# A change to a kernel

A Trainium2 kernel in raw Bass. Each change is traced through the code before it is run; then its result is given, and at the end why.

## The inputs

From the reference program:

~~~python
D_MODEL = 1024
BATCH = 1
SEQ = 256
DEPTH = 4
CHUNK = 64
QBLOCK = 128
ROPE_THETA = 10000.0
EPS = 1e-6
N_MIXERS = 3
N_A = (DEPTH + 2) // 3
N_B = (DEPTH + 1) // 3
N_C = DEPTH // 3
A_WIDTH = D_MODEL
CONV_WIDTH = 3
B_HEADS = 16
B_HEAD_DIM = 64
B_WIDTH = B_HEADS * B_HEAD_DIM
IDX_HEADS = 8
IDX_DIM = 64
IDX_ROPE_DIM = 32
TOPK_MAX = 256
B_IN_COLS = 4 * B_WIDTH + IDX_HEADS * IDX_DIM + IDX_DIM + IDX_HEADS
C_HEADS = 16
C_Q_LORA = 384
C_KV_LORA = 256
C_NOPE = 64
C_ROPE = 32
C_V = 64
C_QK = C_NOPE + C_ROPE
C_WIDTH = C_HEADS * C_V
C_IN_COLS = C_Q_LORA + C_KV_LORA + C_ROPE + C_WIDTH
DEPTH_2 = 2
N_MIXERS_2 = 2
EXPAND = 2
D_INNER = EXPAND * D_MODEL
POOL_WINDOWS = (2, 4, 8, 16)
N_POOL_GROUPS = len(POOL_WINDOWS)
POOL_GROUP_DIM = D_INNER // N_POOL_GROUPS
SB_HEADS = 16
SB_QK_DIM = 64
SB_V_DIM = D_INNER // SB_HEADS
SB_QK_WIDTH = SB_HEADS * SB_QK_DIM
Q_BLOCK = 128
RMS_EPS = 1e-6
N_POOL_LAYERS = (DEPTH_2 + 1) // 2
N_SB_LAYERS = DEPTH_2 // 2
def setup_inputs(seed=0):
    out = dict(first_inputs(seed))
    for name, value in second_inputs(seed + 1).items():
        if name != "x":
            out[name + "_2"] = value
    return out
def setup_inputs(seed=0):
    import zlib
    import numpy as np
    out = dict(_drawn_inputs(seed))
    spreads = {}
    factors = {'b_norm': 2.781,
     'b_q_norm': 8.0,
     'b_k_norm': 8.0,
     'c_norm': 8.0,
     'c_q_lat_norm': 8.0,
     'c_kv_lat_norm': 8.0,
     'c_q_norm': 8.0,
     'c_k_norm': 8.0,
     'norm_g_2': 4.042,
     'pool_scale_2': 7.192,
     'norm_f_2': 2.712}
    for name, (base, spread) in spreads.items():
        noise = np.random.default_rng([zlib.crc32(name.encode()), seed]).standard_normal(out[name].shape)
        drawn = base * np.exp(spread * noise) if base else spread * noise
        out[name] = __import__('jax').numpy.asarray(drawn.astype(out[name].dtype))
    for name, factor in factors.items():
        out[name] = (out[name] * factor).astype(out[name].dtype)
    return out
~~~

## The kernel

This version passes the check below. Parts that the changes do not touch are left out, as marked.

~~~python
from contextlib import ExitStack
import numpy as np
import concourse.bass as bass
from concourse import mybir
F32 = mybir.dt.float32
F32R = mybir.dt.float32r
I32 = mybir.dt.int32
ACT = mybir.ActivationFunctionType
ALU = mybir.AluOpType
ds = bass.ds
P = 128
D = 1024
T = 256
NK = D // P
NT = T // P
SLOT = 4096
EPS = 1e-6
NEG = -1.0e30
HIDDEN = -1.0e38
TAKEN = -3.0e38
TOPK = 64
HEADS = 16
W384 = 384
# ... lines 24 to 26 left out
A0, B0, C0, A1, P0, S0, END = 0, 10, 22, 32, 42, 58, 74
# ... lines 28 to 48 left out
        self.eng, self.sem, self.n, self.reg, self.per = eng, sem, 0, None, 0
# ... lines 50 to 59 left out
def build(nc, a, out):
    ctx = ExitStack()
    with ctx:
# ... lines 63 to 65 left out
        def put(name, shape, dt=F32):
# ... lines 67 to 70 left out
        raw = [put(f"raw{i}", [P, SLOT]) for i in range(2)]
        whi = [put(f"whi{i}", [P, SLOT], F32R) for i in range(2)]
        wlo = [put(f"wlo{i}", [P, SLOT], F32R) for i in range(2)]
        xT = put("xT", [P, NK, T])
        xh_at = base[0]
        xh, xl = put("xh", [P, NK, T], F32R), put("xl", [P, NK, T], F32R)
# ... lines 77 to 97 left out
        score = at("score", [P, W384], F32, arena_at + 37 * tile_bytes)
# ... lines 99 to 124 left out
        pick = put("pick", [P, W384])
        r = put("r", [P, T])
        r2 = put("r2", [P, T])
        rT = put("rT", [P, 8])
# ... lines 129 to 141 left out
        acc = ctx.enter_context(nc.psum_tensor("acc", [P, 4, 512], F32))
        aux = ctx.enter_context(nc.psum_tensor("aux", [P, 4, 512], F32))
        sems = {}
        def sem(name):
            if name not in sems:
                sems[name] = ctx.enter_context(nc.semaphore(name))
            return sems[name]
        landed = [sem("landed0"), sem("landed1")]
        hi_ready, lo_ready = sem("hi_ready"), sem("lo_ready")
        unit_done = sem("unit_done")
# ... lines 152 to 176 left out
        def q_signal(e):
            return (("q_psum", 1), ("q_psum", 2), ("q_psum", 3), ("unit_done", C0 + 5),
                    ("q_psum", 4), ("unit_done", C0 + 6), ("q_psum", 5), ("unit_done", C0 + 7))[e]
        def k_square(e):
            return arena[:, 44 + e % 4, :]
        def turn_bank(i):
            if i < 12:
                return (aux[:, 0, :], aux[:, 1, :], acc[:, 2, :], acc[:, 3, :])[i % 4]
            return (acc[:, 1, :], acc[:, 2, :], acc[:, 3, :], acc[:, 1, :])[i - 12]
        def turn_out(i):
            t = 16 + 2 * i if i < 8 else 2 * (i - 8)
            return arena[0:96, t:t + 2, :], (G_CK if i < 8 else G_CQ)
        def heads96(bank):
            return bank[0:96, :].rearrange("p (n t) -> p n t", n=2)
# ... lines 191 to 197 stand in the diff
            return (acc[:, t, 0:512], acc[:, 2 + t, 0:T], aux[:, 2 + t, 0:T])[piece]
        FINAL = (slice(0, 512), slice(512, 768), slice(768, 1024))
        def aux_tile(n):
            return aux[:, n // 2, (n % 2) * T:(n % 2) * T + T]
# ... lines 202 to 224 left out
        def free_slot(eng, u):
            eng.wait_ge(lo_ready, 2 * u - 2)
        @block.sync
        def _(sp):
            def load(u, pieces):
                if u >= 2:
                    free_slot(sp, u)
                for dst, src in pieces:
                    sp.dma_start(dst, src).then_inc(landed[u % 2], 16)
# ... lines 234 to 245 left out
            def conv_layer(u0, j):
# ... lines 247 to 255 left out
                def step(b, f, guard):
                    dst = slot(b, 8, 512)
                    if guard is not None:
                        sp.wait_ge(lo_ready, guard)
                    for s in range(4):
                        sp.dma_start(dst[:, :, s * P:s * P + P], src[s][:, :, ds(f * P, P)])\
                            .then_inc(landed[b], 16)
# ... lines 263 to 313 left out
            sp.wait_ge(unit_done, S0 + 12)
# ... lines 315 to 321 left out
        def _(act):
# ... lines 323 to 345 left out
            def first_quarter(u, q):
                c = slice(1024 * q, 1024 * q + 1024)
                act.wait_ge(sem(f"first_in{q}" if u == 0 else f"second_in{q}"), 32)
                A(whi[u][:, c], raw[u][:, c], ACT.Copy).then_inc(sem("first_hi") if q % 2 == 0 else hi_ready, 1)
            def split_half(b, lo, hi, third=False):
                A(whi[b][:, lo:hi], (raw_third if third else raw[b])[:, lo:hi], ACT.Copy).then_inc(hi_ready, 1)
            def split_quarter(u, q):
                if q == 0:
                    act.wait_ge(landed[u % 2], 64 * (u // 2))
                    act.wait_ge(unit_done, u - 1)
                c = half_cut(u)[1] // 4
                ins = A(whi[u % 2][:, c * q:c * q + c], raw[u % 2][:, c * q:c * q + c], ACT.Copy)
                if q % 2:
                    ins.then_inc(hi_ready, 1)
            def split(u, part=(0, 1)):
                cut, end = half_cut(u)
                if 0 in part:
                    act.wait_ge(landed[u % 2], 64 * (u // 2))
                    if u >= 2:
                        act.wait_ge(unit_done, u - 1)
                    split_half(u % 2, 0, cut)
                if 1 in part:
                    split_half(u % 2, cut, end)
# ... lines 369 to 380 left out
            def root(m, log=False):
                act.wait_ge(sem("ms_ready"), m + 1)
                if log:
                    me.link(A(rT[:, 2:4], rT[:, 0:2], ACT.Ln))
                    A(rT[:, 4:6], rT[:, 2:4], ACT.Exp, scale=-0.5).then_inc(sem("sd_ready"), 1)
                    return
                A(rT[:, 2:4], rT[:, 0:2], ACT.Sqrt).then_inc(sem("sd_ready"), 1)
            def y_high(count, dst, src):
                act.wait_ge(sem("y_ready"), count)
                A(dst, src, ACT.Copy).then_inc(sem("yh_ready"), 1)
            y_count = [0]
            def conv_layer(u0, m):
                cgS, zr, sz, yA = (arena[:, n, :] for n in (10, 12, 14, 17))
                def step(b, i, j, u):
                    act.wait_ge(unit_done, u + 1)
                    A(cgS, acc_tile(b, 1), ACT.Copy).then_inc(sem("cg_ready"), 1)
                    act.wait_ge(landed[b], i * 64 + 64 * (u0 // 2 + 1))
# ... lines 398 to 403 left out
                    A(yh[:, ds(j, 1), :], yA, ACT.Copy).then_inc(sem("yh_ready"), 1)
# ... lines 405 to 415 left out
                first_quarter(1, q)
            act.wait_ge(sem("angle_ready"), 2)
            for s in range(2):
                A(trig[:, s, :, :], work[:, 2 + s, 0:96].rearrange("p (t c) -> p t c", t=NT), ACT.Sin)\
# ... lines 420 to 429 stand in the diff
                    if j >= 4:
                        act.wait_ge(sem("turned"), j - 3)
                    A(raw_slot(j), acc[:, 2 * (TOKEN_UNITS[e] % 2) + j % 2, :], ACT.Copy, scale=rT[:, 4 + j % 2:5 + j % 2])\
                        .then_inc(sem("tok_raw"), 1)
            def token_squares(e):
                for j in (2 * e, 2 * e + 1):
                    act.wait_ge(sem("tok_raw"), j + 1)
                    if j >= 4:
                        act.wait_ge(sem("square_used"), j - 3)
                    A(square_slot(j), raw_slot(j), ACT.Square).then_inc(sem("tok_square"), 1)
            def token_out(e):
                for j in (2 * e, 2 * e + 1):
                    act.wait_ge(sem("turned"), j + 1)
                    t0, t = TOKEN_TILES[e], j % 2
                    A(arena[:, t0:t0 + 4, t * P:t * P + P], turned_bank(j).rearrange("p (n t) -> p n t", n=4), ACT.Copy)\
                        .then_inc(sem("tok_out"), 1)
            def half_root(g):
# ... lines 447 to 456 stand in the diff
            act.wait_ge(sem("ki_row"), 1)
            for t in range(NT):
                A(kis[:, t, 0:64], acc[:, 3, 72 * t:72 * t + 64], ACT.Copy, scale=rT[:, 4 + t:5 + t])
# ... lines 460 to 504 stand in the diff
            silu(24, 4, 1)
            def softmax_heads(layer):
                nc.scalar.preload_act_table_set("natural_log_exp_and_others")
                h0 = HEADS * layer
                y_count[0] += 8
# ... lines 510 to 517 stand in the diff
                        A(L[:, 0:P], L[:, 0:P], ACT.Exp, bias=st[:, 0:1], scale=nf[:, i:i + 1], accum_out=st[:, 2:3])\
                            .then_inc(sem("exp_ready"), 1)
                        A(L[:, P:W384], L[:, P:W384], ACT.Exp, bias=st[:, 1:2], scale=nf[:, HEADS + i:HEADS + i + 1],
                          accum_out=st[:, 3:4]).then_inc(sem("exp_ready"), 1)
                    if 2 <= i <= HEADS + 1:
# ... lines 523 to 526 left out
                        A(work[:, 2 + h % 2, :], aux[:, 2 + h % 2, 0:W384], ACT.Copy)\
                            .then_inc(sem("pt_ready"), 1)
                    if layer == 0 and i in SPARSE_SPLITS:
# ... lines 530 to 547 left out
            def turn_copy(i):
                act.wait_ge(sem("head_turned"), i + 1)
                dst, gain = turn_out(i)
                A(dst, heads96(turn_bank(i)), ACT.Copy, scale=G[0:96, gain:gain + 1]).then_inc(sem("turn_out_a"), 1)
# ... lines 552 to 564 left out
            act.wait_ge(unit_done, C0 + 2)
# ... lines 566 to 573 left out
            A(lat[:, 0, 0:336], acc[:, 2, 0:336], ACT.Copy, scale=lfac[:, 2:3]).then_inc(sem("lat_a"), 1)
# ... lines 575 to 583 left out
            for c in range(4):
# ... lines 585 to 588 left out
                A(kfull[2 * (c // 2)][:, h:h + 4, 0:64], src[:, :, 0:64], ACT.Copy).then_inc(sem("k_raw_a"), 1)
# ... lines 590 to 601 left out
            for c in range(4):
# ... lines 603 to 606 left out
                A(qraw[2 * g][:, h:h + 4, :], src, ACT.Copy).then_inc(sem("q_out_a"), 1)
# ... lines 608 to 636 left out
            for i, (kind, g) in enumerate(POOL_UNITS):
# ... lines 638 to 648 left out
                if (kind, g) in (("z", 0), ("mix", 0), ("mix", 1), ("mix", 2)):
                    n = g + (kind == "mix")
                    act.wait_ge(sem("pooled"), n + 1)
                    A(ph[:, :, :], pad[2][:, :, 16:16 + T], ACT.Copy).then_inc(sem("ph_ready"), 1)
# ... lines 653 to 700 left out
            act.wait_ge(sem("rt_ready"), 7)
# ... lines 702 to 708 left out
        def _(dve):
            me = Chain(dve, sem("dve_chain"))
            V = nc.vector
            TT, TS, STT = V.tensor_tensor, V.tensor_scalar, V.scalar_tensor_tensor
            def split_half(b, lo, hi, third=False):
                TT(wlo[b][:, lo:hi], (raw_third if third else raw[b])[:, lo:hi], whi[b][:, lo:hi].bitcast(F32),
                   ALU.subtract).then_inc(lo_ready, 1)
            def first_quarter(u, q):
# ... lines 717 to 719 left out
                else:
                    dve.wait_ge(hi_ready, 2 * u + q // 2 + 1)
                TT(wlo[u][:, c], raw[u][:, c], whi[u][:, c].bitcast(F32), ALU.subtract)\
                    .then_inc(sem("first_lo") if q % 2 == 0 else lo_ready, 1)
            def split_quarter(u, q):
                if q % 2 == 0:
                    dve.wait_ge(hi_ready, 2 * u + 1 + q // 2)
# ... lines 727 to 729 left out
                if q % 2:
                    ins.then_inc(lo_ready, 1)
            def split(u, part=(0, 1)):
                cut, end = half_cut(u)
                if 0 in part:
                    dve.wait_ge(hi_ready, 2 * u + 1)
                    split_half(u % 2, 0, cut)
                if 1 in part:
                    dve.wait_ge(hi_ready, 2 * u + 2)
                    split_half(u % 2, cut, end)
            def renorm(m, gain):
                for c in range(5):
                    if c < 4:
# ... lines 743 to 746 left out
                        elif m:
                            dve.wait_ge(unit_done, (A0, B0, C0, A1, P0, S0, END)[m])
# ... lines 749 to 753 left out
                        else:
                            TT(dst, src, dst, ALU.add).then_inc(sem("x_ready"), 1)
                    if c and gain is not None:
                        dve.wait_ge(sem("x_ready"), 4 * m + c)
                        for n in (2 * c - 2, 2 * c - 1):
                            dve.wait_ge(sem("xh_ready"), 8 * m + n + 1)
                            STT(xl[:, n, :], xT[:, n, :], G[:, gain + n:gain + n + 1], xh[:, n, :].bitcast(F32),
                                ALU.mult, ALU.subtract).then_inc(sem("xl_ready"), 1)
                    if m == 0 and c:
                        first_quarter(0, c - 1)
            def token_squares(m):
                dve.wait_ge(sem("sq_ready"), 2 * m + 2)
                me.link(TT(arena[:, 0:4, :], arena[:, 0:4, :], arena[:, 4:8, :], ALU.add))
                me.link(TT(arena[:, 0:2, :], arena[:, 0:2, :], arena[:, 2:4, :], ALU.add))
                TT(arena[:, 0, :], arena[:, 0, :], arena[:, 1, :], ALU.add).then_inc(sem("sq_sum"), 1)
            def newton(x, ms, t):
                me.link(TT(t, x, x, ALU.mult))
                me.link(STT(t, t, -0.5, ms, ALU.mult, ALU.mult))
                return STT(x, t, 1.5, x, ALU.add, ALU.mult)
            def factor(m, square=False, spread=True, log=False):
                dve.wait_ge(sem("ssq_done"), m + 1)
                TS(rT[:, 0:2], aux[:, 0, 0:2], 1.0 / D, EPS, ALU.mult, ALU.add).then_inc(sem("ms_ready"), 1)
                dve.wait_ge(sem("ms_ready"), m + 1)
                dve.wait_ge(sem("sd_ready"), m + 1)
                if not log:
                    me.link(V.reciprocal(rT[:, 4:6], rT[:, 2:4]))
                newton(rT[:, 4:6], rT[:, 0:2], rT[:, 6:8]).then_inc(sem("rt_ready"), 1)
                if spread:
                    spread_copy(m, square)
# ... lines 783 to 790 left out
            def take(u, t, name, scale=None, s=None, space=acc):
                dve.wait_ge(unit_done, u + 1)
# ... lines 793 to 806 left out
            V.tensor_copy(G[:, 16:G_COLS], aux[:, 2, 16:G_COLS]).then_inc(sem("g_ready"), 1)
            dve.wait_ge(sem("g_ready"), 1)
            factor(0, square=True)
            def conv_layer(u0, j2, k):
# ... lines 811 to 814 left out
                def step(b, j, u):
                    dve.wait_ge(unit_done, u + 1)
# ... lines 817 to 820 left out
                    dve.wait_ge(hi_ready, u * 2 + 5)
# ... lines 822 to 826 left out
                    me.link(STT(c1, upad[:, 0:T], col(w0, j), c1, ALU.mult, ALU.add))
                    dve.wait_ge(hi_ready, u * 2 + 6)
# ... lines 829 to 835 left out
                    for b in range(2):
                        step(b, i * 2 + b, i * 2 + (u0 + b))
                me.leave(3)
            conv_layer(A0, 0, 0)
# ... lines 840 to 847 stand in the diff
                    t, n = j % 2, 16 if e == 0 else 32
                    dve.wait_ge(sem("tok_raw"), j + 1)
                    if j >= 2:
                        dve.wait_ge(sem("tok_done"), j - 1)
                    raw, turn = by_head(raw_slot(j)), by_head(turn_slot(j))
                    sin = idx_tab[:, 1, t, :] if e == 0 else qk_tab[:, 1 - e % 2, 1, t, :]
                    TT(turn[:, :, 0:n], raw[:, :, n:2 * n], over_heads(sin[:, 0:n]), ALU.mult)
                    TT(turn[:, :, n:2 * n], raw[:, :, 0:n], over_heads(sin[:, n:2 * n]), ALU.mult)\
                        .then_inc(sem("tok_turn"), 1)
            def token_sums(e):
                for j in (2 * e, 2 * e + 1):
                    c = HEADS * (j % 2) + 8 * (e // 3)
                    dve.wait_ge(sem("tok_square"), j - 1)
                    V.tensor_reduce(hf[:, 0, 1 - e % 2, c:c + 8], by_head(square_slot(j)), mybir.AxisListType.X, ALU.add)\
                        .then_inc(sem("square_used"), 1)
            def half_mean(g):
                dve.wait_ge(sem("square_used"), 4 * g + 4)
                TS(half_heads(0, g), half_heads(0, g), 1 / 64, EPS, ALU.mult, ALU.add).then_inc(sem("hmB_ready"), 1)
            def half_factor(g):
                dve.wait_ge(sem("hrB_ready"), g + 1)
                me.link(newton(half_heads(1, g), half_heads(0, g), half_heads(2, g)))
                q = fqB.rearrange("p (t g h) -> p t g h", t=NT, g=2)[:, :, g, :]
                nq = nf[:, :].rearrange("p (t g h) -> p t g h", t=NT, g=2)[:, :, g, :]
                me.link(TS(q, q, 64 ** -0.5, None, ALU.mult))
                TS(nq, q, -1.0, None, ALU.mult).then_inc(sem("hfB_ready"), 1)
            split(B0 + 2, (1,))
            token_turn(0)
# ... lines 875 to 877 left out
            me.link(TS(wi[:, :, :], wi[:, :, :], float(8 ** -0.5 * 64 ** -0.5), None, ALU.mult))
            TT(ki_b[:, :, 0:16], kis[:, :, 16:32], idx_tab[:, 1, :, 0:16], ALU.mult)
            me.link(TT(ki_b[:, :, 16:32], kis[:, :, 0:16], idx_tab[:, 1, :, 16:32], ALU.mult))
            me.link(TT(kis[:, :, 0:32], kis[:, :, 0:32], idx_tab[:, 0, :, :], ALU.mult))
# ... lines 882 to 893 stand in the diff
                    if h == 0:
                        ins = TS(score[:, lo:hi], src[:, lo:hi], w, None, ALU.mult)
                    else:
                        ins = STT(score[:, lo:hi], src[:, lo:hi], w, score[:, lo:hi], ALU.mult, ALU.add)
                    if t == 0:
                        ins.then_inc(sem("idx_half"), 1)
                    else:
# ... lines 901 to 934 stand in the diff
                dve.wait_ge(sem("pv_done"), n)
                dve.wait_ge(sem("z_ready"), gates)
                dve.wait_ge(sem("yl_ready"), gate_n[0])
                TT(ytmp[:, :], o, arena[:, z0 + t, :], ALU.mult).then_inc(sem("y_ready"), 1)
                gate_n[0] += 1
            gate_n = [8]
            def softmax_heads(layer, bias, z0):
                h0 = HEADS * layer
                for i in range(HEADS + 4):
                    if layer == 0 and i == 10:
                        take(B0 + 9, 28, "z_raw")
                    if layer == 1 and i == 10:
# ... lines 947 to 978 left out
            dve.wait_ge(lo_ready, 2 * (B0 + 11) + 2)
# ... lines 980 to 982 left out
            def turn_copy(i):
                dve.wait_ge(sem("head_turned"), i + 1)
                dst, gain = turn_out(i)
                TS(dst, heads96(turn_bank(i)), G[0:96, gain:gain + 1], None, ALU.mult).then_inc(sem("turn_out_v"), 1)
            def latent_low(n):
                gain = G_KVL + n - 3 if n >= 3 else G_QL + n
                STT(yl[:, n, :], aux_tile(n - 3) if n >= 3 else acc_tile(1, n), G[:, gain:gain + 1],
                    yh[:, n, :].bitcast(F32), ALU.mult, ALU.subtract).then_inc(sem("latl_ready"), 1)
            split(C0 + 2, (0,))
            factor(2, spread=False, log=True)
            dve.wait_ge(sem("rt_ready"), 3)
# ... lines 994 to 1001 left out
            TS(lms[:, :], lms[:, :], EPS, None, ALU.add).then_inc(sem("lat_ms"), 1)
# ... lines 1003 to 1012 left out
            TS(lat[:, 1, 0:336], acc[:, 3, 0:336], lfac[:, 3:4], None, ALU.mult).then_inc(sem("lat_v"), 1)
# ... lines 1014 to 1023 left out
            def k_factor(g):
                dve.wait_ge(sem("k_root"), g + 1)
                newton(c_heads(1, 1, g), c_heads(0, 1, g), c_heads(2, 1, g)).then_inc(sem("k_factor"), 1)
# ... lines 1027 to 1058 left out
            for c in range(4):
# ... lines 1060 to 1072 left out
                if c % 2:
                    dve.wait_ge(sem("q_summed"), 4 * g + 4)
                    TS(c_heads(0, 0, g), c_heads(0, 0, g), 1 / 96, EPS, ALU.mult, ALU.add).then_inc(sem("q_ms"), 1)
# ... lines 1076 to 1087 left out
            dve.wait_ge(lo_ready, 2 * (C0 + 9) + 2)
# ... lines 1089 to 1099 left out
            def pool_y_low(g):
                dve.wait_ge(sem("yh_ready"), 32 + g + 1)
                rows = slice(4 * (g % 2), 4 * (g % 2) + 4)
                hi, lo = (yh, yl) if g < 2 else (y2h, y2l)
                TT(lo[:, rows, :], arena[:, 39:43, :], hi[:, rows, :].bitcast(F32), ALU.subtract)\
                    .then_inc(sem("yl_ready"), 1)
            for i, (kind, g) in enumerate(POOL_UNITS):
                dve.wait_ge(unit_done, P0 + i + 1)
# ... lines 1108 to 1150 left out
            for i in range(HEADS + 3):
                if 1 <= i <= HEADS:
# ... lines 1153 to 1155 left out
                    STT(l, work[:, h % 2, :], 0.0, l, ALU.max, ALU.add).then_inc(sem("sp_ready"), 1)
                if i < HEADS:
# ... lines 1158 to 1160 left out
                    TT(work[:, i % 2, :], aux[:, i % 2, 0:W384], mask[:, :], ALU.add).then_inc(sem("zs_ready"), 1)
# ... lines 1162 to 1195 left out
            STT(rT[:, 0:2], lss[:, 4:6], 1.0 / D, lss[:, 6:8], ALU.mult, ALU.add).then_inc(sem("ms_ready"), 1)
            weighted(2)
            dve.wait_ge(sem("ms_ready"), 7)
            dve.wait_ge(sem("sd_ready"), 7)
            newton(rT[:, 4:6], rT[:, 0:2], rT[:, 6:8]).then_inc(sem("rt_ready"), 1)
            dve.wait_ge(sem("rt_ready"), 7)
# ... lines 1202 to 1206 left out
        def _(pool):
            TT, TS = nc.gpsimd.tensor_tensor, nc.gpsimd.tensor_scalar
# ... lines 1209 to 1258 left out
            def token_squares(m):
                pool.wait_ge(sem("sq_ready"), 2 * m + 2)
                me.link(TT(arena[:, 0:4, :], arena[:, 0:4, :], arena[:, 4:8, :], ALU.add))
                me.link(TT(arena[:, 0:2, :], arena[:, 0:2, :], arena[:, 2:4, :], ALU.add))
                TT(arena[:, 0, :], arena[:, 0, :], arena[:, 1, :], ALU.add).then_inc(sem("sq_sum"), 1)
# ... lines 1264 to 1280 left out
            for half in range(2):
                c = slice(16 * half, 16 * half + 16)
                nc.gpsimd.tensor_copy(idx_tab[:, 0, :, c], cosI).then_inc(sem("tab_ready"), 1)
                TS(idx_tab[:, 1, :, c], sinI, 1.0 if half else -1.0, None, ALU.mult).then_inc(sem("tab_ready"), 1)
# ... lines 1285 to 1294 left out
            def token_rope(j):
                e, t = j // 2, j % 2
                pool.wait_ge(sem("tok_turn"), j + 1)
                raw, turn = by_head(raw_slot(j)), by_head(turn_slot(j))
                if e == 0:
                    raw, turn = raw[:, :, 0:32], turn[:, :, 0:32]
# ... lines 1301 to 1315 left out
            def y_parts(hi, lo):
                pool.wait_ge(sem("y_ready"), yl_n[0] + 1)
                nc.gpsimd.tensor_copy(hi, ytmp[:, :]).then_inc(sem("yh_ready"), 1)
                y_low(lo, ytmp[:, :], hi)
            def attention_low(u):
                for t in range(NK):
                    y_parts(yh[:, t, :], yl[:, t, :])
                    if t in (4, 5):
                        c = slice(1024 * (t - 2), 1024 * (t - 2) + 1024)
                        pool.wait_ge(hi_ready, 2 * u + 2)
                        TT(wlo[u % 2][:, c], raw[u % 2][:, c], whi[u % 2][:, c].bitcast(F32), ALU.subtract)\
                            .then_inc(lo_ready if t == 5 else sem("low_quarter"), 1)
# ... lines 1328 to 1344 left out
            for g in range(2):
                for t in range(NT):
# ... lines 1347 to 1352 left out
                    TT(q, q, qturn[:, :, :], ALU.add).then_inc(sem("q_done"), 1)
# ... lines 1354 to 1363 left out
            for g in range(4):
                pool.wait_ge(sem("xb_taken"), 2 * g + 2)
                src = 0
                for n in range(ORDER[g] + 1):
                    w, lo = 2 ** n, 2 ** (n + 1) - 1
# ... lines 1369 to 1375 left out
                TT(pad[2][:, :, mid], pad[src][:, :, mid], pad[0][:, :, mid], ALU.subtract).then_inc(sem("pooled"), 1)
                pool.wait_ge(sem("ph_ready"), g + 1)
                TT(pl[:, :, :], pad[2][:, :, mid], ph[:, :, :].bitcast(F32), ALU.subtract).then_inc(sem("pl_ready"), 1)
# ... lines 1379 to 1382 left out
            for h in range(HEADS):
                hi, lo = (yh[:, h], yl[:, h]) if h < 8 else (ySh[:, h - 8], ySl[h // 4 - 2][:, h % 4])
# ... lines 1385 to 1387 left out
        def _(pe):
# ... lines 1389 to 1397 left out
            def unit(u, tiles, h, l, before=None, k0=0, first=True, part=None):
                K, C = unit_shape(u)
                wh, wl = w_view(u, K, C)
                ka, kn = part or (0, K)
                for k in range(ka, ka + kn):
                    if u < 2 and k % 4 == 0:
                        pe.wait_ge(sem("first_lo"), 2 * u + k // 4 + 1)
                    if u < 2 and k % 4 == 2:
                        pe.wait_ge(lo_ready, 2 * u + k // 4 + 1)
                    if u >= 2 and k == 0:
                        pe.wait_ge(lo_ready, 2 * u + 1)
                    if u >= 2 and k == (K + 1) // 2:
                        pe.wait_ge(lo_ready, 2 * u + 2)
                    if before:
                        before(k)
                    for n, (o, c, m) in enumerate(tiles):
                        ins = three(o, wh[:, k, c:c + m], wl[:, k, c:c + m], h[:, k0 + k, :], l[:, k0 + k, :],
                                    first and k == 0 and n % 2 == 0)
                if ka + kn == K:
                    ins.then_inc(unit_done, 1)
            def in_tiles(s):
                return [(acc_tile(s, n), P * n, P) for n in range(4)]
# ... lines 1420 to 1426 left out
            def square_sums(m):
# ... lines 1428 to 1437 left out
                ins.then_inc(sem("ssq_done"), 1)
# ... lines 1439 to 1443 left out
            def spread(m):
                pe.wait_ge(sem("rt_ready"), m + 1)
# ... lines 1446 to 1448 left out
            def out_unit(u, k0, h, l, wait, first):
                unit(u, [(aux_tile(n), P * n, P) for n in range(NK)], h, l, wait, k0=k0, first=first)
            def last_out_unit(u, k0, h, l, before):
                wh, wl = w_view(u, 4, 1024)
                pe.wait_ge(lo_ready, 2 * u + 2)
# ... lines 1454 to 1460 left out
                ins.then_inc(unit_done, 1)
# ... lines 1462 to 1473 left out
            def transpose_parameters():
# ... lines 1475 to 1477 left out
                nc.tensor.transpose(aux[:, 2, P:P + 18], grow[0:18, 1, :], ident[0:18, 0:18]).then_inc(sem("g_psum"), 1)
# ... lines 1479 to 1481 left out
            def conv_layer(u0, m, k, y0):
                unit(u0, in_tiles(0), xh, xl, x_wait(m))
# ... lines 1484 to 1486 left out
                with pe.Fori(1, 4) as i:
                    for b in range(2):
                        pe.wait_ge(sem("acc_free"), i * 2 + (8 * k + b - 1))
                        for kt in range(8):
                            if kt in (0, 4):
                                pe.wait_ge(lo_ready, i * 4 + (2 * (u0 + b) + 1 + kt // 4))
                            for n in range(4):
                                ins = three(acc_tile(b, n), whv[b][:, kt, P * n:P * n + P],
                                            wlv[b][:, kt, P * n:P * n + P], xh[:, kt, :], xl[:, kt, :],
                                            kt == 0 and n % 2 == 0)
                        ins.then_inc(unit_done, 1)
                out_pair(u0 + 8, y0)
            conv_layer(A0, 0, 0, 0)
            def token_unit(u, before=None, part=(0, 8)):
# ... lines 1501 to 1507 stand in the diff
                    for t in range(NT):
                        tok = slice(t * P, t * P + P)
                        ins = three(acc[:, 2 * (u % 2) + t, 0:c_], xh[:, k, tok], xl[:, k, tok], wh[:, k, :],
                                    wl[:, k, :], k == 0)
                if sum(part) == 8:
                    ins.then_inc(unit_done, 1)
            def turn_tokens(e):
                for j in (2 * e, 2 * e + 1):
# ... lines 1516 to 1522 stand in the diff
            def spread_at(m, at):
                def before(k):
                    if k == at:
                        spread(m)
                return before
            token_unit(B0, x_wait(1))
            square_sums(1)
            unit(B0 + 1, [(acc[0:72, 2, 0:T], 0, 72)], xh, xl)
            def taken(name, count):
                pe.wait_ge(sem(name), count)
            def ki_rows(k):
                if k == 2:
                    spread(1)
                if k == 4:
                    taken("ki_flat", 1)
                    for t in range(NT):
# ... lines 1539 to 1551 stand in the diff
                    taken("ki_out", 1)
                    taken("tok_out", 2)
                if h >= 2:
                    pe.wait_ge(sem("idx_relu"), h - 1)
                t, rows = 32 + h // 2, slice(64 * (h % 2), 64 * (h % 2) + 64)
# ... lines 1557 to 1562 stand in the diff
                        turn_tokens(at[k])
                return before
# ... lines 1565 to 1579 stand in the diff
                    if k in (0, 4):
                        pe.wait_ge(lo_ready, 2 * u + 1 + k // 4)
                    for t in range(NT):
                        tok = slice(t * P, t * P + P)
                        ins = three(acc[:, 2 * s + t, :], xh[:, k, tok], xl[:, k, tok], wh[:, k, :],
                                    wl[:, k, :], k == 0)
                if k0 + kn == 8:
                    ins.then_inc(unit_done, 1)
# ... lines 1588 to 1600 left out
            def attention_out(u, y0, k, half):
                wh, wl = w_view(u, 4, 1024)
                if k % 2 == 0:
                    pe.wait_ge(lo_ready, 2 * u + 1 + k // 2)
# ... lines 1605 to 1609 left out
                if k == 3 and half == 1:
                    ins.then_inc(unit_done, 1)
# ... lines 1612 to 1626 left out
            def turn_heads(i):
                if 4 <= i < 12:
                    taken("turn_out_v" if i % 2 else "turn_out_a", (i - 4) // 2 + 1)
                elif i > 12:
# ... lines 1631 to 1635 left out
                        ins = nc.tensor.transpose(o[0:96, T * n + t * P:T * n + t * P + P], src[t][:, 2 * (i % 4) + n, :], ident)
                ins.then_inc(sem("head_turned"), 1)
            def paired_heads(layer, q, k, v, filler):
                h0 = HEADS * layer
                for j in range(HEADS // 2 + 2):
# ... lines 1641 to 1648 stand in the diff
                                taken("turn_out_v", 5)
                        for i in (2 * j, 2 * j + 1):
                            mm(aux[:, i % 2, 0:P], q(i)[:, 0:P], k(i)[:, 0:P], True)
                        for i in (2 * j, 2 * j + 1):
                            mm(aux[:, i % 2, P:W384], q(i)[:, P:T], k(i), True).then_inc(sem("s_psum"), 1)
                    if j >= 2:
                        t = j - 2
                        pe.wait_ge(sem("pt_ready"), h0 + 2 * t + 2)
                        if t:
                            pe.wait_ge(sem("y_ready"), 8 + 8 * layer + t)
                        if layer == 0 and t in (0, 4):
                            taken("v_ready", 2 + t // 2)
                        for n, (c, p) in enumerate(((0, slice(0, T)), (P, slice(T, W384)))):
                            for h in (2 * t, 2 * t + 1):
                                o = acc[64 * (h % 2):64 * (h % 2) + 64, 0, T * (t % 2):T * (t % 2) + T]
                                ins = mm(o[:, c:T], v[:, n, 64 * h:64 * h + 64], work[:, 2 + h % 2, p], n == 0)
                                if n:
# ... lines 1666 to 1673 stand in the diff
                            if h >= 2:
                                pe.wait_ge(sem("pt_ready"), h0 + h - 1)
                            for n in range(3):
                                ins = nc.tensor.transpose(aux[:, 2 + h % 2, n * P:n * P + P],
                                                          logit_buf(h)[0][:, n * P:n * P + P], ident)
                            ins.then_inc(sem("pt_psum"), 1)
                    filler(2 * j + 1)
            def attention_last_out(u, y0):
# ... lines 1682 to 1684 left out
                pe.wait_ge(lo_ready, 2 * u + 4)
# ... lines 1686 to 1692 left out
                ins.then_inc(unit_done, 1)
# ... lines 1694 to 1713 left out
            token_unit(C0, x_wait(2))
            token_unit(C0 + 1, sums_late)
            unit(C0 + 2, [(aux_tile(4 + n), P * n, P) for n in range(4)], xh, xl, latent_turns)
            def latent_event(e, u, n0, kn, c, width):
                wh, wl = w_view(u, *unit_shape(u))
                tok = slice(e % 2 * P, e % 2 * P + P)
                for k in range(kn):
                    if c == 0 and e % 2 == 0 and k in (0, (kn + 1) // 2):
                        pe.wait_ge(lo_ready, 2 * u + 1 + (k > 0))
# ... lines 1723 to 1775 left out
            unit(S0, in_tiles(0), xh, xl, x_wait(5))
# ... lines 1777 to 1787 left out
            def stick_out(u, kt, half):
                wh, wl = w_view(u, 4, 1024)
                if half == 0 and kt % 2 == 0:
                    pe.wait_ge(lo_ready, 2 * u + 1 + kt // 2)
                h = 4 * (u - S0 - 12) + kt
                pe.wait_ge(sem("yl_ready"), 36 + h + 1)
                hi, lo = (yh[:, h, :], yl[:, h, :]) if h < 8 else (ySh[:, h - 8, :], ySl[h // 4 - 2][:, h % 4, :])
# ... lines 1795 to 1798 left out
                if kt == 3 and half == 1:
                    ins.then_inc(unit_done, 1)
            for i in range(HEADS + 2):
                if i < HEADS and i % 2 == 0:
# ... lines 1803 to 1806 left out
                    for h in (i, i + 1):
                        mm(aux[:, h % 2, T:W384], k(h)[:, P:T], q(h)[:, P:T], True).then_inc(sem("z_psum"), 1)
                if 1 <= i <= HEADS:
# ... lines 1810 to 1816 left out
                    mm(o[:, T:W384], tri, sp[:, T:W384], False).then_inc(sem("c_psum"), 1)
# ... lines 1818 to 1837 left out
                if i >= 2:
                    h = i - 2
                    pe.wait_ge(sem("a_ready"), h + 1)
                    pe.wait_ge(sem("v_ready"), 4 + 2 * (h // 4 + 1))
# ... lines 1842 to 1847 left out
                    mm(o[:, P:T], vS[:, 1, P * h:P * h + P], w[:, T:W384], False).then_inc(sem("sb_pv"), 1)
# ... lines 1849 to 1861 left out
            pe.wait_ge(lo_ready, 2 * u + 2)
            pe.wait_ge(sem("yl_ready"), 52)
            for n in range(NK):
# ... lines 1865 to 1869 left out
                if n == NK - 1:
                    ins.then_inc(unit_done, 1)
# ... lines 1872 to 1897 left out
~~~

## The check

Each version is built for the chip and then run in the instruction-level simulator with its race detector on. The run must end, and the outputs must be finite and agree with the reference within bounds. A version can fail by a data race, a semaphore race, a deadlock, NaN or inf, wrong values, a read of memory that it has not written, or a refusal by the build. The simulator fills memory that was never written with NaN and refuses most reads of bytes that still belong to an earlier tile.

## Change 1, to the kernel above

~~~diff
--- before.py
+++ after.py
@@ -191,7 +191,7 @@
         TOKEN_UNITS = (B0, B0 + 2, B0 + 3, B0 + 4, B0 + 5)
         TOKEN_TILES = (32, 0, 8, 4, 12)
         def turned_bank(j):
-            return aux[:, 2 + j % 2, :] if j < 8 else acc[:, 1, :]
+            return aux[:, 2 + j % 2, :]
         def logit_buf(h):
             return work[:, (0, 1, 4, 5)[h % 4], :], stat[:, h % 4, :]
         def final_bank(piece, t):
@@ -420,10 +420,17 @@
                     .then_inc(sem("trig_ready"), 1)
             root(0)
             conv_layer(A0, 0)
+            nc.scalar.preload_act_table_set("natural_log_exp_and_others")
             renorm(1, G_B)
             split(B0 + 1)
-            root(1)
-            nc.scalar.preload_act_table_set("natural_log_exp_and_others")
+            def first_half(u):
+                act.wait_ge(landed[u % 2], 64 * (u // 2))
+                act.wait_ge(unit_done, u - 1)
+                for q in range(2):
+                    c = slice(1024 * q, 1024 * q + 1024)
+                    A(whi[u % 2][:, c], raw[u % 2][:, c], ACT.Copy).then_inc(hi_ready if q else sem("quarter_hi"), 1)
+            first_half(B0 + 2)
+            root(1, log=True)
             def token_raw(e):
                 act.wait_ge(unit_done, TOKEN_UNITS[e] + 1)
                 for j in (2 * e, 2 * e + 1):
@@ -447,10 +454,9 @@
                 act.wait_ge(sem("hmB_ready"), g + 1)
                 me.link(A(half_heads(1, g), half_heads(0, g), ACT.Ln))
                 A(half_heads(1, g), half_heads(1, g), ACT.Exp, scale=-0.5).then_inc(sem("hrB_ready"), 1)
-            split(B0 + 2, (0,))
+            split(B0 + 2, (1,))
             act.wait_ge(sem("rt_ready"), 2)
             token_raw(0)
-            split(B0 + 2, (1,))
             act.wait_ge(unit_done, B0 + 2)
             A(kif[:, :], acc[0:72, 2, 0:T], ACT.Copy).then_inc(sem("ki_flat"), 1)
             split(B0 + 3, (0,))
@@ -460,45 +466,47 @@
                 A(wi[:, t, :], acc[:, 3, 72 * t + 64:72 * t + 72], ACT.Copy, scale=rT[:, 4 + t:5 + t])\
                     .then_inc(sem("ki_raw"), 1)
             split(B0 + 3, (1,))
-            token_raw(1)
-            split(B0 + 4, (0,))
             act.wait_ge(sem("ki_turned"), 1)
             A(arena[:, 36, :], aux[:, 0, 0:T], ACT.Copy).then_inc(sem("ki_out"), 1)
             token_out(0)
-            token_squares(1)
-            split(B0 + 4, (1,))
-            token_raw(2)
+            token_raw(1)
             for h in range(8):
                 act.wait_ge(sem("idx_s"), h + 1)
                 if h >= 2:
                     act.wait_ge(sem("idx_used"), h - 1)
                 A(relu[h % 2][:, :], aux[:, h % 2, 0:W384], ACT.Relu).then_inc(sem("idx_relu"), 1)
                 if h == 1:
-                    split(B0 + 5, (0,))
-                if h == 3:
-                    token_squares(2)
-                if h == 5:
-                    split(B0 + 5, (1,))
+                    split(B0 + 4, (0,))
+                if h == 2:
+                    token_squares(1)
+                if h == 4:
+                    split(B0 + 4, (1,))
+            token_raw(2)
+            split(B0 + 5, (0,))
+            token_squares(2)
+            token_out(1)
+            split(B0 + 5, (1,))
             half_root(0)
             token_raw(3)
             split(B0 + 6, (0,))
             token_squares(3)
-            token_out(1)
+            token_out(2)
             split(B0 + 6, (1,))
             token_raw(4)
             split(B0 + 7, (0,))
             token_squares(4)
-            token_out(2)
             split(B0 + 7, (1,))
+            token_out(3)
             half_root(1)
-            token_out(3)
-            split(B0 + 8)
+            split(B0 + 8, (0,))
             def values(v, u, n, s):
                 act.wait_ge(unit_done, u + 1)
                 for t in range(NT):
                     A(v[:, t, 512 * n:512 * n + 512], acc[:, 2 * s + t, :], ACT.Copy,
                       scale=rT[:, 4 + t:5 + t]).then_inc(sem("v_ready"), 1)
             values(vB, B0 + 6, 0, 0)
+            split(B0 + 8, (1,))
+            token_out(4)
             def silu(t, n, count):
                 act.wait_ge(sem("z_raw"), count)
                 A(arena[:, t:t + n, :], arena[:, t:t + n, :], ACT.Silu).then_inc(sem("z_ready"), 1)
@@ -510,8 +518,6 @@
                 for i in range(HEADS + 2):
                     if layer == 0 and i == 4:
                         values(vB, B0 + 8, 1, 1)
-                    if layer == 0 and i == 2:
-                        token_out(4)
                     if i < HEADS:
                         L, st = logit_buf(i)
                         act.wait_ge(sem("logits"), h0 + i + 1)
@@ -840,8 +846,23 @@
             split(A0 + 10)
             renorm(1, G_B)
             split(B0 + 1)
-            factor(1, spread=False)
-            split(B0 + 2, (0,))
+            def mean_square(m):
+                dve.wait_ge(sem("ssq_done"), m + 1)
+                TS(rT[:, 0:2], aux[:, 0, 0:2], 1.0 / D, EPS, ALU.mult, ALU.add).then_inc(sem("ms_ready"), 1)
+            def first_half(u):
+                for q in range(2):
+                    c = slice(1024 * q, 1024 * q + 1024)
+                    if q == 0:
+                        dve.wait_ge(sem("quarter_hi"), 1)
+                    else:
+                        dve.wait_ge(hi_ready, 2 * u + 1)
+                    TT(wlo[u % 2][:, c], raw[u % 2][:, c], whi[u % 2][:, c].bitcast(F32), ALU.subtract)\
+                        .then_inc(lo_ready if q else sem("quarter_lo"), 1)
+            mean_square(1)
+            first_half(B0 + 2)
+            dve.wait_ge(sem("ms_ready"), 2)
+            dve.wait_ge(sem("sd_ready"), 2)
+            newton(rT[:, 4:6], rT[:, 0:2], rT[:, 6:8]).then_inc(sem("rt_ready"), 1)
             dve.wait_ge(sem("tab_ready"), 12)
             def token_turn(e):
                 for j in (2 * e, 2 * e + 1):
@@ -882,12 +903,8 @@
             me.link(TT(kis[:, :, 0:32], kis[:, :, 0:32], ki_b[:, :, :], ALU.add))
             V.tensor_copy(kis[:, :, 64:P], kis[:, :, 0:64]).then_inc(sem("ki_done"), 1)
             split(B0 + 3, (1,))
-            split(B0 + 4, (0,))
             token_turn(1)
-            split(B0 + 4, (1,))
-            token_sums(1)
-            token_turn(2)
-            for h in range(8):
+            def index_head(h):
                 dve.wait_ge(sem("idx_relu"), h + 1)
                 for t, (lo, hi) in enumerate(((0, P), (P, W384))):
                     w, src = wi[:, t, h:h + 1], relu[h % 2]
@@ -901,34 +918,50 @@
                         ins.then_inc(sem("idx_used"), 1)
                 dve.wait_ge(sem("idx_half"), h + 1)
                 dve.wait_ge(sem("idx_used"), h + 1)
-                if h == 2:
-                    split(B0 + 5, (0,))
-                if h == 4:
-                    token_sums(2)
-                    half_mean(0)
-                if h == 6:
-                    split(B0 + 5, (1,))
-            half_factor(0)
-            def top64(lo, hi):
+            def hide(lo, hi):
                 s = score[:, lo:hi]
                 me.link(STT(s, mask[:, lo:hi], HIDDEN / NEG, s, ALU.mult, ALU.add))
-                for _ in range(TOPK // 8):
+            def take_largest(lo, hi, rounds):
+                s = score[:, lo:hi]
+                for _ in range(rounds):
                     me.link(V.max(top8[:, :], s))
                     me.link(V.match_replace(s, top8[:, :], s, TAKEN))
-                TS(pick[:, lo:hi], s, (HIDDEN + TAKEN) / 2, NEG, ALU.is_gt, ALU.mult).then_inc(sem("picked"), 1)
+            def chosen(lo, hi):
+                TS(pick[:, lo:hi], score[:, lo:hi], (HIDDEN + TAKEN) / 2, NEG, ALU.is_gt, ALU.mult).then_inc(sem("picked"), 1)
+            for h in range(8):
+                index_head(h)
+                if h == 2:
+                    split(B0 + 4, (0,))
+                if h == 4:
+                    token_sums(1)
+                if h == 5:
+                    split(B0 + 4, (1,))
             dve.wait_ge(sem("mask_in"), 16)
-            top64(0, P)
+            hide(0, P)
+            take_largest(0, P, 3)
+            token_turn(2)
+            split(B0 + 5, (0,))
+            token_sums(2)
+            half_mean(0)
+            take_largest(0, P, 2)
+            half_factor(0)
+            split(B0 + 5, (1,))
+            take_largest(0, P, 3)
+            chosen(0, P)
+            token_turn(3)
             split(B0 + 6, (0,))
-            token_turn(3)
             token_sums(3)
             split(B0 + 6, (1,))
-            top64(P, W384)
+            hide(P, W384)
+            take_largest(P, W384, 3)
+            token_turn(4)
             split(B0 + 7, (0,))
-            token_turn(4)
             token_sums(4)
             half_mean(1)
             split(B0 + 7, (1,))
             half_factor(1)
+            take_largest(P, W384, 5)
+            chosen(P, W384)
             split(B0 + 8)
             take(B0 + 7, 24, "z_raw")
             def gate(t, z0, o, n, gates):
@@ -1501,7 +1534,9 @@
                 k_, c_ = unit_shape(u)
                 wh, wl = w_view(u, k_, c_)
                 for k in range(part[0], part[0] + part[1]):
-                    if k in (0, 4):
+                    if u == B0 + 2 and k in (0, 2):
+                        pe.wait_ge(lo_ready if k else sem("quarter_lo"), 2 * u + 1 if k else 1)
+                    elif k in (0, 4):
                         pe.wait_ge(lo_ready, 2 * u + 1 + k // 4)
                     if before:
                         before(k)
@@ -1516,7 +1551,7 @@
                     pe.wait_ge(sem("tok_done"), j + 1)
                     o = turned_bank(j)
                     if j >= 2:
-                        pe.wait_ge(sem("tok_out"), j if j >= 9 else j - 1)
+                        pe.wait_ge(sem("tok_out"), j - 1)
                     for n in range(4):
                         ins = nc.tensor.transpose(o[:, P * n:P * n + P], raw_slot(j)[:, P * n:P * n + P], ident)
                     ins.then_inc(sem("turned"), 1)
@@ -1539,13 +1574,11 @@
                         ins = nc.tensor.transpose(acc[:, 3, 72 * t:72 * t + 72], kif[:, t * P:t * P + P],
                                                   ident[0:72, 0:72])
                     ins.then_inc(sem("ki_row"), 1)
-            def ki_turn(k):
-                if k == 2:
+                if k == 7:
                     taken("ki_done", 1)
                     for t in range(NT):
                         ins = nc.tensor.transpose(aux[:, 0, t * P:t * P + P], kis[:, t, :], ident)
                     ins.then_inc(sem("ki_turned"), 1)
-                if k == 4:
                     turn_tokens(0)
             def index_scores(h):
                 if h == 0:
@@ -1557,6 +1590,14 @@
                 o = aux[:, h % 2, :]
                 mm(o[:, 0:P], arena[rows, t, 0:P], arena[rows, 36, 0:P], True)
                 mm(o[:, P:W384], arena[rows, t, P:T], arena[rows, 36, :], True).then_inc(sem("idx_s"), 1)
+            def index_first(k):
+                if k:
+                    index_scores(k - 1)
+            def index_last(k):
+                if k == 0:
+                    index_scores(7)
+                if k == 3:
+                    turn_tokens(1)
             def turn_at(at):
                 def before(k):
                     if k in at:
@@ -1565,15 +1606,15 @@
             taken("tok_raw", 2)
             token_unit(B0 + 2, ki_rows)
             taken("ki_raw", 2)
-            token_unit(B0 + 3, ki_turn)
+            token_unit(B0 + 3, index_first)
             taken("tok_raw", 4)
-            token_unit(B0 + 4, index_scores)
+            token_unit(B0 + 4, index_last)
             taken("tok_raw", 6)
-            token_unit(B0 + 5, turn_at({2: 1}))
+            token_unit(B0 + 5, turn_at({5: 2}))
             taken("tok_raw", 8)
-            token_unit(B0 + 6, turn_at({4: 2}))
+            token_unit(B0 + 6, turn_at({4: 3}))
             taken("tok_raw", 10)
-            unit(B0 + 7, in_tiles(1), xh, xl, turn_at({4: 3}))
+            unit(B0 + 7, in_tiles(1), xh, xl, turn_at({6: 4}))
             def v_unit(u, s, k0=0, kn=8):
                 wh, wl = w_view(u, 8, 512)
                 for k in range(k0, k0 + kn):
@@ -1641,8 +1682,6 @@
                     if j < HEADS // 2:
                         if j:
                             pe.wait_ge(sem("logits"), h0 + 2 * j)
-                        if layer == 0 and j == 4:
-                            taken("tok_out", 10)
                         if layer == 1:
                             taken("turn_out_v" if j % 2 else "turn_out_a", (8 + j) // 2 + 1)
                             if j == 0:
@@ -1666,8 +1705,7 @@
                                     ins.then_inc(sem("pv_done"), 1)
                     filler(2 * j)
                     if layer == 0 and j == 1:
-                        taken("v_ready", 2)
-                        turn_tokens(4)
+                        taken("tok_out", 10)
                     if 1 <= j <= HEADS // 2:
                         for h in (2 * j - 2, 2 * j - 1):
                             pe.wait_ge(sem("p_ready"), h0 + h + 1)
~~~

### Trace

1. Hunks in order.
 - `turned_bank(j)`: j = 8, 9 move from `acc[:,1]` to `aux[:,2]` and `aux[:,3]`.
 - ACT: the table preload moves up; new `first_half(B0+2)` in two 1024-column quarters with new semaphores `quarter_hi` and `quarter_lo`; `root(1, log=True)`.
 - ACT: `split`, `token_raw`, `token_squares`, `token_out` are reordered; `token_out(4)` leaves `softmax_heads`.
 - DVE: `factor(1)` becomes `mean_square(1)`, `first_half`, two waits, `newton`. `top64` is cut into `hide`, `take_largest`, `chosen`, with token work between.
 - PE: `token_unit` gets a quarter wait; the `tok_out` wait is always `j - 1`; the ki turn moves to B0+2 k = 7; index scores move to B0+3 and B0+4; turns of tokens 1 to 4 sit in B0+4 to B0+7; `paired_heads` waits `tok_out` 10 at j == 1.

2. Quarter split, u = 12, buffer 0. ACT waits `landed[0]` 384 and `unit_done` 11, so unit 10, the last reader of whi[0] and wlo[0], is done. Quarter 0 increments `quarter_hi`, quarter 1 `hi_ready` to 25. DVE waits `quarter_hi` 1, then `hi_ready` 25, and increments `quarter_lo` 1, then `lo_ready` 25. A quarter of 1024 columns is k = 0, 1 at C = 512. PE waits `quarter_lo` 1 at k = 0, `lo_ready` 25 at k = 2, and falls to the `elif` with 26 at k = 4. The later `split(B0 + 2, (1,))` on each engine supplies `hi_ready` 26 and `lo_ready` 26. Two increments per unit remain, so `free_slot` still counts right, and the load for u = 14 waits 26, after both quarters on the in-order DVE queue.

3. Does ACT or DVE block there? ACT needs B0 done, which rests on the DVE `renorm(1)` issued earlier. DVE `mean_square(1)` needs `ssq_done` 2, which PE issues after B0 and before B0+1. `root(1)` waits `ms_ready` 2, incremented by `mean_square`, before DVE waits `sd_ready` 2. No circle.

4. Log root values: Ln writes rT[2:4], linked; Exp with scale -0.5 writes rT[4:6], an inverse root. `newton(rT[:, 4:6], rT[:, 0:2], ...)` refines it without a reciprocal, the same arithmetic as `factor(2, log=True)`. DVE waits both `ms_ready` 2 and `sd_ready` 2 first. Earlier readers of rT[4:6] belong to m = 0, long before `unit_done` 11, which ACT has awaited.

5. Ki turn at B0+2 k = 7. Could it wait on something behind B0+2? `ki_done` needs `ki_raw`, which needs ACT past `split(B0 + 3, (0,))`: `unit_done` 12, units 0 to 11, true by then. `ki_row` is issued at k = 4. DVE before `ki_done` holds `split(B0+2,(1,))` and `token_turn(0)`, fed by `token_raw(0)` at `unit_done` 11, then lines 875 to 877, left out and unchanged. `turn_tokens(0)` needs `tok_done` 1, 2 from Pool, fed by `tok_turn`. It closes. The kis transpose overwrites aux bank 0; DVE's read there preceded `ki_done`.

6. Index loop. B0+3 runs `index_scores(k-1)`: k = 1 gives h = 0, k = 7 gives h = 6; h = 7 follows at B0+4 k = 0. h = 0 waits `ki_out` 1 and `tok_out` 2; ACT issues both before `token_raw(1)`. PE k = 4 needs `lo_ready` 28, which DVE gives before `token_turn(1)`.
 At relu h = 1 ACT does `split(B0 + 4, (0,))`, waiting `unit_done` 13, that is B0+2 done: true. DVE answers after head 2 with `lo_ready` 29. PE needs 29 before h = 7; head 2 does not depend on h = 7. ACT's second half follows relu 4, DVE's follows head 5, and PE needs 30 only at B0+4 k = 4, after h = 7 was issued. `token_sums(1)` at head 4 waits `tok_square` 1, 2, which ACT issues after relu 2. All advance.
 Banks aux 0 and 1: h waits `idx_relu` h - 1, so h = 2 waits 1 and h = 7 waits 6.

7. Accumulator banks: B0+2 uses acc 0, 1 after `tok_raw` 2; B0+3 acc 2, 3 after `ki_raw` 2; B0+4 after `tok_raw` 4; B0+5 after 6; B0+6 after 8; B0+7 after 10. Each `tok_raw` wait is the read of the unit two back, in `TOKEN_UNITS` order. No overlap.

8. Token 2 stage. ACT: `token_raw(2)` (`unit_done` 14, `turned` 1, 2), `split(B0+5,(0,))`, squares (`square_used` 1, 2), `token_out(1)` (`turned` 3, 4 from B0+4 k = 3), second half, `half_root(0)`. DVE: `token_turn(2)`, split, `token_sums(2)`, `half_mean(0)` at `square_used` 4, two rounds, `half_factor(0)`, then `split(B0+5,(1,))`. Does PE need `lo_ready` 32 before `half_root(0)` can run? Only at B0+5 k = 4, and `half_root(0)` needs nothing from B0+5. `turn_tokens(2)` at k = 5 waits `tok_out` 3, 4, already past.

9. Stages 3 and 4. `token_out(2)` needs `turned` 6, hence `lo_ready` 32, which precedes DVE's `token_turn(3)`. `split(B0 + 6, (1,))` on ACT follows it; PE needs 34 at B0+6 k = 4, then turns token 3 with `tok_out` 5, 6. `token_squares(4)` waits `square_used` 5, 6. `token_out(3)` needs `turned` 8 in B0+6, before `half_root(1)`; DVE issues `lo_ready` 36 before it waits in `half_factor(1)`. `turn_tokens(4)` at B0+7 k = 6 waits `tok_out` 7, 8. ACT `split(B0+8,(0,))` waits `unit_done` 17, B0+6 done. `token_out(4)` waits `turned` 10, before `silu`. No cycle.

10. Raw-slot reuse: j = 4 waits `turned` 1 and j = 8 waits 5; `turned` implies `tok_done`, hence DVE's reads. Squares of token 1 precede `token_raw(3)` on ACT. The slots' addresses are left out; the depth is read from the `j - 3` waits.

11. Selection: columns 0 to 127 get 3 + 2 + 3 = 8 rounds, the rest 3 + 5 = 8, equal to `TOPK // 8`. Every `max`, `match_replace` and `hide` is inside `me.link`, so `chosen` reads settled scores. `index_head` waits `idx_half` and `idx_used` for its own writes. Interposed work writes hf, wlo and turn slots; `top8` is only touched here among printed lines.

12. Heads. The removed `taken("v_ready", 2)` guarded acc 1 for the turn there; that write is gone, and acc 0 at t = 0 still has `taken("v_ready", 2 + t // 2)`. Aux 2 and 3 are now read by `token_out(4)`; the first probability transposes at j = 1 come after `taken("tok_out", 10)`. Head pairs at j = 0 need tokens 1 and 2, `tok_out` 6; PE awaited 8 in `turn_tokens(4)`. Pair j = 4 is covered by the wait for 10 at j = 1.

13. `token_out(4)` writes arena tiles 12 to 15 earlier than before; other users of those tiles in left-out lines cannot be checked. Printed users (24, 28, 32 to 36, 37 for scores) do not meet them.

14. Forecast: no printed line yields a cycle, an unguarded overwrite or a changed value. The riskiest new access is token 4's turn in aux 2 and 3, closed by `taken("tok_out", 10)`. Remaining doubt is arena placement in lines left out. A pass is expected.

Verdict before the run: it passes the check (chance of passing: 84 in 100).

### Result

The version failed with a data race.

~~~text
RaceCondition: Single-core race (core 0)
READ(pick_110) without proper synchronization with prior op WRITE(pick_110) which is DVE instruction #236, but this READ is only synchronized with DVE instructions through #235.
Prior Instruction I-2302 : DVE TensorScalarPtr wait:S[dve_chain]>=80 out=[dt.float32@pick_110_set+128:[[384, 128], [1, 256]]] in=[dt.float32@score_80_set+128:[[384, 128], [1, 256]], -200000000000000000000000000000000000000, -1000000000000000000000000000000] op0=AluOpType.is_gt reverse0=False op1=AluOpType.mult reverse1=False apply_transpose=False is_tensor_scalar_addr=False is_scalar_tensor_tensor=False is_tensor_tensor_scan=False negate_second_output=False  update:S[picked]++1
Current Instruction I-2312 : DVE TENSOR_TENSOR_REDUCE_ADD_MIN out=[dt.float32@work_117_set+128:[[2304, 128], [1, 256]], dt.float32@stat_116_set+1:[[16, 128], [1, 1]]] in=[dt.float32@aux_set+128:[[2048, 128], [1, 256]], dt.float32@pick_110_set+128:[[384, 128], [1, 256]], 300000000000000000000000000000000000000, -1] isa_opcode=174 verify=True op_name=TENSOR_TENSOR_REDUCE_ADD_MIN rd1_en=True subdim=0 shape=CustomDveShape.TTSS imm2=0.0 row=1 perf_max=0 stateful=False 
~~~

## Trying a fix

The message sets a DVE read of `pick` columns 128 to 383 (I-2312, the masking add with row minimum) against the DVE write I-2302 of the same columns, instruction #236. That write is `chosen(P, W384)`; the read is likely in the left-out lines of `softmax_heads`. I-2302 waits `dve_chain` 80, so DVE is known complete only through #235. Its own `picked` increment is awaited at no printed line. Before the change, `half_mean(1)` followed `top64(P, W384)` and waited `square_used` 8, raised by later DVE sums; that covered the pick. Moving `chosen(P, W384)` behind `half_factor(1)` removed this cover. A repair needs DVE to await `picked` 2 before the heads. `chosen(0, P)` still precedes `half_mean(1)` and the linked rounds, so it needs nothing.

~~~diff
--- before.py
+++ after.py
@@ -963,4 +963,5 @@
             take_largest(P, W384, 5)
             chosen(P, W384)
+            dve.wait_ge(sem("picked"), 2)
             split(B0 + 8)
             take(B0 + 7, 24, "z_raw")
~~~

The two `chosen` calls raise `picked` to 2, the second on completion of #236, so every later DVE read of `pick` is ordered after both writes. DVE waits only on instructions it has already issued, so no circle can form. The count assumes no other `picked` increment in left-out lines. The larger doubt is a second fault behind this one, in the heads or in arena and `work` placement that the first run did not reach. Chance of passing: 83 in 100.

The patched version passed the check.

The run confirms that the awaited `picked` 2 ends the reported race and that no second fault shows in the check; the patched version was not run on a chip. The patch cures the fault. Placed before `split(B0 + 8)`, the wait also holds those subtractions until the pick is complete. That the reader sits in `softmax_heads`, and that no left-out line raises `picked`, remain guesses.

## Why change 1 failed

The rule comes from the message: a read needs a wait or an explicit drain that covers the earlier write, even on one engine.

On a chip the two subtractions of `split(B0 + 8)` run between write and read. The Trainium skill's VectorE page measured that one intervening DVE op removes the stale read, though AWS's compiler wants a semaphore. Harm is unlikely, but not run.

The trace in hindsight. Step 11 stops short. It says, truly, "so `chosen` reads settled scores" and follows `score` into `chosen`, but never follows `pick` out of it. It did not ask whether the consumer is ordered, though `chosen` is unlinked and increments only `picked`, for which no DVE wait is printed.

The diff showed the loss: in the new order no wait on DVE's own later increments is printed between `chosen(P, W384)` and `softmax_heads`. The reading instruction itself is left out of the printed kernel; the message shows it.

Step 14 ranked PSUM reuse as the riskiest access instead, and its forecast of a pass was false. Step 13 is false in its list of printed users: `conv_layer` takes arena tiles 12 and 14 (`zr`, `sz`), and `turn_out` reaches tiles 12 to 15 for i = 14 and 15. The patched version passed, so the check found no fault there. Step 11's list of what the interposed work writes is incomplete: `half_factor(0)` also writes `nf`. That omission has no part in this failure.

To carry over. When a DVE write is moved past later DVE work, list the waits that used to stand between it and its reader, and check that one still covers the write. For this race detector, queue order alone did not order this DVE read after the DVE write.
